# A change to a kernel

A Trainium2 kernel in raw Bass. Each change is traced through the code before it is run; then its result is given, and at the end why.

## The inputs

From the reference program:

~~~python
D_MODEL = 2048
BATCH = 1
SEQ = 512
DEPTH = 1
CHUNK = 64
Q_BLOCK = 128
N_MIXERS = 3
N_HEADS = 4
HEAD_DIM = 256
ATTN_WIDTH = N_HEADS * HEAD_DIM
DIFF_QK_DIM = HEAD_DIM // 2
D_FF = -(-8 * D_MODEL // (3 * 256)) * 256
RMS_EPS = 1e-6
DIFF_EPS = 1e-5
ALIBI_MAX_EXP = 8.0
HI = lax.Precision.HIGHEST
kernel_name = "chunk_causal_hybrid_fox_stickbreak_diffattn"
_drawn_inputs = setup_inputs
def setup_inputs(seed: int = 0) -> dict:
    key = jax.random.key(seed)
    keys = jax.random.split(key, 20)
    D, H, A = D_MODEL, N_HEADS, ATTN_WIDTH
    n_fox = len(range(0, DEPTH, N_MIXERS))
    n_sb = len(range(1, DEPTH, N_MIXERS))
    n_diff = len(range(2, DEPTH, N_MIXERS))
    def nrm(i, shape, scale):
        return jax.random.normal(keys[i], shape, jnp.float32) * scale
    return {
        "x": nrm(0, (BATCH, SEQ, D), 1.0),
        "norm_mix": 1.0 + nrm(1, (DEPTH, D), 0.02),
        "fox_w_in": nrm(2, (n_fox, D, 3 * A + H), D ** -0.5),
        "fox_b_f": 2.0 + nrm(3, (n_fox, H), 0.5),
        "fox_w_out": nrm(4, (n_fox, A, D), A ** -0.5),
        "sb_w_in": nrm(5, (n_sb, D, 3 * A), D ** -0.5),
        "sb_w_out": nrm(6, (n_sb, A, D), A ** -0.5),
        "diff_w_in": nrm(7, (n_diff, D, 3 * A), D ** -0.5),
        "diff_lambda_q1": nrm(8, (n_diff, DIFF_QK_DIM), 0.1),
        "diff_lambda_k1": nrm(9, (n_diff, DIFF_QK_DIM), 0.1),
        "diff_lambda_q2": nrm(10, (n_diff, DIFF_QK_DIM), 0.1),
        "diff_lambda_k2": nrm(11, (n_diff, DIFF_QK_DIM), 0.1),
        "diff_subln": 1.0 + nrm(12, (n_diff, HEAD_DIM), 0.02),
        "diff_w_out": nrm(13, (n_diff, A, D), A ** -0.5),
        "norm_ffn": 1.0 + nrm(14, (DEPTH, D), 0.02),
        "ffn_w_gate_up": nrm(15, (DEPTH, D, 2 * D_FF), D ** -0.5),
        "ffn_w_down": nrm(16, (DEPTH, D_FF, D), D_FF ** -0.5),
        "final_norm": 1.0 + nrm(17, (D,), 0.02),
    }
def setup_inputs(seed=0):
    import zlib
    import numpy as np
    out = dict(_drawn_inputs(seed))
    spreads = {}
    factors = {'norm_mix': 4.331, 'norm_ffn': 4.0, 'final_norm': 2.822}
    for name, (base, spread) in spreads.items():
        noise = np.random.default_rng([zlib.crc32(name.encode()), seed]).standard_normal(out[name].shape)
        drawn = base * np.exp(spread * noise) if base else spread * noise
        out[name] = __import__('jax').numpy.asarray(drawn.astype(out[name].dtype))
    for name, factor in factors.items():
        out[name] = (out[name] * factor).astype(out[name].dtype)
    return out
~~~

## The kernel

This version passes the check below. Parts that the changes do not touch are left out, as marked.

~~~python
from contextlib import ExitStack
import concourse.bass as bass
from concourse import mybir
F32 = mybir.dt.float32
F32R = mybir.dt.float32r
ALU = mybir.AluOpType
ACT = mybir.ActivationFunctionType
AX = mybir.AxisListType.X
P = 128
SLAB = 2048
RAW = 3
RING = 2
# ... lines 13 to 18 left out
class At:
    def __init__(self, off, per=0, i=0):
        assert per % (RAW * RING) == 0
        self.off, self.per, self.i = off, per, i
        self.raw, self.ring = off % RAW, off % RING
    def count(self, more=0):
        return self.per * self.i + (self.off + more)
    def landed(self):
        return (16 * (self.per // RAW)) * self.i + 16 * (self.off // RAW + 1)
    def plus(self, j):
        return At(self.off + j, self.per, self.i)
HALF = 256
QK8 = 8
# ... lines 32 to 38 stand in the diff
class Unit:
    def __init__(self, r, u):
        self.r, self.u = r, u
        self.nth = u - PLAIN if r is None else u
        self.first = 8 + 7 * self.nth if r is None else 7 * u
    def part(self, e):
        return counted(G0_PARTS, G_PARTS, self.r, self.first + e + 1)
    def product(self, e):
        return counted(G0_PARTS, G_PARTS, self.r, self.first + e + 1)
    def sums(self, j):
        return counted(2, 8, self.r, 2 * self.nth + j)
    def added_by_dma(self):
        return 16 if self.r is None else 64 * self.r + 16 * (1 + self.nth + 1)
    def combined(self, j):
        return counted(6, 24, self.r, 6 * self.nth + j)
    def copied(self, j):
        return counted(2, 8, self.r, 2 * self.nth + j)
    def taken(self, j):
        return counted(3, 12, self.r, 3 * self.nth + j)
    def silu_before(self):
        return counted(4, 4, self.r, self.u)
    def acts(self):
        return counted(4, 4, self.r, self.u)
    def next(self):
        return Unit(self.r, self.u + 1)
class Down:
    def __init__(self, r, j):
# ... lines 66 to 72 stand in the diff
        return Down(self.r, self.j + 1)
    def count(self, e):
# ... lines 75 to 80 stand in the diff
        return counted(7, 7, self.r, e)
    def batch(self):
        return 16 if self.r is None else 16 * self.r + 32
LOADS_0 = {("plain", 0): (2, 1), ("plain", 1): (3, 1), ("plain", 2): (4, 1), ("plain", 3): (5, 1),
           ("plain", 4): (0, 1), ("plain", 5): (1, 1), ("plain", 6): (4, 2), ("plain", 7): (5, 2),
           ("B11", 3): (2, 2), ("B12", 3): (3, 2), ("B22", 3): (4, 3), ("B21", 3): (5, 3)}
SLOT_LOADS_0 = (1, 1, 2, 2, 3, 3)
SLOT_LOADS = (2, 2, 2, 2, 4, 4)
SLOTS = {"B11": (0, 2), "B12": (1, 3), "B22": (4, 4), "B21": (5, 5)}
def fox_layer(nc, x, norm_mix, w_in, b_f, w_out, norm_ffn, w_gu, w_down, norm_out, out):
    _, S, D = x.shape
# ... lines 92 to 94 left out
    F = w_down.shape[1]
# ... lines 96 to 100 left out
    G = 4
    GROUPS = F // P // G
    FFN = 3 * G
    SCALE = HD ** -0.5
    FIRST_WO = PER_HEAD * H
    FIRST_FFN = FIRST_WO + 2 * NC
    SLABS = FIRST_FFN + FFN * GROUPS
    TRI = NT * (NT + 1) // 2 * P
    assert S == BANK and ND * P == SLAB and NC == NT == G == 4 and NH == 2 and GROUPS * G * P == F
    assert FIRST_FFN % RING == 0 and SCALE == 2.0 ** -4
# ... lines 111 to 123 left out
    with ExitStack() as ctx:
        def sb(name, shape, dt=F32):
            return ctx.enter_context(nc.sbuf_tensor(name, shape, dt))
        def sem(name):
            return ctx.enter_context(nc.semaphore(name))
# ... lines 129 to 136 left out
        gain_out = placed("gain_out", 56, [P, D])
        scratch = placed("scratch", 104, [P, NT, BANK])
        pack = [placed(f"pack{i}", kb, [P, 1, 8 * HALF]) for i, kb in enumerate((16, 48))]
        down_slot = [placed(f"down_slot{i}", kb, [P, PAIRS, BANK]) for i, kb in enumerate((0, 120, 184, 192, 128, 8))]
        OPERAND_AT = (32, 136, 144, 96, 112, 40, 24)
        operand = [[placed(f"operand{e}_{n}", kb + 4 * part, [P, PAIRS, HALF], F32R) for part, n in enumerate(("hi", "lo"))]
                   for e, kb in enumerate(OPERAND_AT)]
        operand_raw = [placed(f"operand{e}_raw", kb + 4, [P, PAIRS, HALF]) for e, kb in enumerate(OPERAND_AT)]
# ... lines 145 to 191 left out
        pairs = sb("pairs", [P, 2])
# ... lines 193 to 214 left out
        PART_OF = ("B11", "B11", "B11", "B21", "B12", "B22", "B11")
        UNIT_BANKS = ((0, 1, 2, 3), (4, 7, 5, 6))
        def bank_of(at, which):
            return UNIT_BANKS[0 if at.r is None else (at.u + 1) % 2][which]
# ... lines 219 to 225 left out
        def ring(r, part, n):
            at = (n + G0_PARTS) % 2 if r is None else n % 2
            return split[part][:, 0, at * PART:(at + 1) * PART]
        def parts(r, more):
            return counted(G0_PARTS, G_PARTS, r, more)
        def place(r, name, i):
            if (name, i) in LOADS_0 and r is None:
                return LOADS_0[name, i]
            n = SLOTS[name][i % 2]
            before = i - G if r is None else i
            return n, (SLOT_LOADS_0[n] if r is None else 0) + (before // 2 if n < 4 else before) + 1
        def wait_loaded(eng, r, name, i):
            n, nth_load = place(r, name, i)
            eng.wait_ge(part_in[n], 16 * nth_load if r is None else (16 * SLOT_LOADS[n]) * r
                        + 16 * (SLOT_LOADS_0[n] + nth_load))
        EIGHTHS = (0, 3, 4, 5, 2, 6, 7)
# ... lines 242 to 248 stand in the diff
            return down_slot[down_place(dn, name)][:, 0:dn.pairs, :].rearrange("p q n -> p (q n)")
        def wait_down_loaded(eng, dn, name):
            n = down_place(dn, name)
# ... lines 252 to 257 left out
        def down_banks(dn, which):
            first = BANK_PAIRS[(2 * dn.j + which) % 4]
            return ps[:, first:first + 2, :]
        DOWN_SEVEN = ((0, 0, 0, 1), (1, 1, 1, 1), (0, 0, 1, -1), (1, 0, 1, 1), (0, 1, 1, -1), (2, 0, 0, 1), (0, 1, 0, 1))
        def y_pair(dn, e):
            _, half, second, _ = DOWN_SEVEN[e]
            cb = dn.j + 2 * second
            return xres[:, 2 * half:2 * half + 2, cb * BANK:(cb + 1) * BANK]
        def is_last(r):
            return isinstance(r, int) and r == GROUPS - 2
        LAST_UNIT = Unit(GROUPS - 2, G - 1)
        x_in = [sem(f"x_in{i}") for i in range(NT)]
        gain_in = sem("gain_in")
# ... lines 271 to 319 left out
        t_lo = sem("t_lo")
        highs_read = sem("highs_read")
        product = sem("product")
# ... lines 323 to 330 left out
        a_done = sem("a_done")
# ... lines 332 to 345 left out
        d_sum = sem("d_sum")
        d_hi = sem("d_hi")
        d_lo = sem("d_lo")
# ... lines 349 to 354 stand in the diff
        def pad(part):
            return oT[0][:, part * 4:(part + 1) * 4, :].rearrange("p a b -> p (a b)").rearrange(
                "p (k n) -> p k n", n=P)
# ... lines 358 to 380 left out
        def wait_used(eng, at):
# ... lines 382 to 384 left out
            elif n < FIRST_FFN:
                cb, second = divmod(n - FIRST_WO, 2)
                if second:
# ... lines 388 to 395 left out
        def _(sp):
            def load(at, view, source, first=False):
                if not first:
                    sp.wait_ge(lo_ready, at.count(1 - RAW))
# ... lines 400 to 402 left out
            def load_head(h):
                at = At(0, PER_HEAD, h)
                for j in range(PER_HEAD):
                    a = at.plus(j)
                    col = h * HD + ((j // NH) * A + (j % NH) * P)
                    load(a, tile_of(a, P), w_in_v[:, :, bass.ds(col, P)],
                         first=isinstance(h, int) and j < RAW)
            for tb in range(NT):
                sp.dma_start(xres[:, tb, :], x_v[:, tb, :]).then_inc(x_in[tb], 16)
                if tb == 0:
                    sp.dma_start(gain[:], norm_mix.rearrange("a d -> (a d)").partition_broadcast(P)
                                 ).then_inc(gain_in, 16)
# ... lines 415 to 417 left out
            sp.dma_start(bf_all[:], b_f.rearrange("a h -> (a h)").partition_broadcast(P)).then_inc(bf_in, 16)
            load_head(0)
            with sp.Fori(1, H) as h:
# ... lines 421 to 427 left out
            def load_part(r, name, i):
                n, _ = place(r, name, i)
                if name == "plain":
                    up, second, u = i % 4 >= 2, i % 2, 1 + i // 4
                else:
                    up, second, u = name in ("B12", "B22"), name in ("B21", "B22"), i
                col = u * P + up * F if r is None else (G * P) * r + (G * P + u * P + up * F)
                sp.dma_start(slot(n).rearrange("p (k n) -> p k n", n=P),
                             w_gu_v[:, QK8 * second:QK8 * second + QK8, bass.ds(col, P)]).then_inc(part_in[n], 16)
# ... lines 437 to 439 left out
            def load_after(at):
                more = G - at.u - 1 if is_last(at.r) else 2
                if more > 1:
                    sp.wait_ge(t_lo, at.part(4))
                    load_part(at.r, "B12", at.u + 2)
                if at.r is None:
                    store_pack(0, 0, 4)
                elif at.u == 0:
                    store_pack(2 * at.r + 1, 1, 8 * at.r + 8)
                elif at.u == 2:
                    store_pack(2 * at.r + 2, 0, 8 * at.r + 12)
                if more:
                    sp.wait_ge(t_lo, at.part(5))
                    load_part(at.r, "B22", at.u + 1)
                    sp.wait_ge(t_lo, at.part(6))
                    load_part(at.r, "B21", at.u + 1)
                if more > 1:
                    load_part(at.r, "B11", at.u + 2)
            def load_down(dn, name):
                second = name in ("B21", "B22")
                cb = dn.j + (2 if name in ("B12", "B22") else 0)
                n = down_place(dn, name)
                sp.dma_start(down_slot[n][:, 0:dn.pairs, :],
                             w_down_v[:, bass.ds(dn.first_pair, dn.pairs), int(second), cb * BANK:(cb + 1) * BANK]
                             ).then_inc(down_in[n], 16)
            def load_operand(dn, e):
                sp.dma_start(operand_raw[e][:, 0:dn.pairs, :],
                             a_load[:, bass.ds(dn.first_pair, dn.pairs), EIGHTHS[e], :]).then_inc(operand_in[e], 16)
            def load_after_down(dn):
                last = isinstance(dn.r, int) and dn.r == LAST_BATCH
                more = 1 - dn.j if last else 2
                then = dn.next()
                def operands(*es):
                    if dn.j == 1 and more:
                        for e in es:
                            sp.wait_ge(d_product, dn.count(e) + 1)
                            load_operand(then, e)
                operands(0, 1, 2)
                if more:
                    sp.wait_ge(d_lo, dn.count(4) + 1)
                    load_down(then, "B22")
                if more > 1:
                    load_down(then.next(), "B12")
                operands(3, 4)
                if more:
                    sp.wait_ge(d_lo, dn.count(6) + 1)
                    load_down(then, "B21")
                if more > 1:
                    load_down(then.next(), "B11")
                operands(5, 6)
# ... lines 490 to 493 left out
            for n, name, i in ((1, "B11", 3), (2, "B12", 3), (3, "plain", 6), (4, "plain", 7), (6, "B12", 4),
                               (7, "B22", 3), (8, "B21", 3)):
                sp.wait_ge(t_lo, n)
# ... lines 497 to 500 left out
            sp.wait_ge(t_lo, at.part(4))
            load_part(None, "B12", 5)
            store_pack(0, 0, 4)
            sp.wait_ge(t_lo, at.part(5))
            load_part(None, "B22", 4)
            sp.wait_ge(t_lo, at.part(6))
            load_part(None, "B21", 4)
            load_part(None, "B11", 5)
            with sp.Fori(0, GROUPS - 2) as r:
                for u in range(G):
                    load_after(Unit(r, u))
            for u in range(G):
                load_after(Unit(GROUPS - 2, u))
            at, first, second = LAST_UNIT, Down(None, 0), Down(None, 1)
            for which in range(2):
                sp.wait_ge(stored[which], 16 * (GROUPS - which))
            sp.wait_ge(product, at.product(0))
            load_down(first, "B11")
            load_operand(first, 0)
            sp.wait_ge(product, at.product(1))
            load_down(first, "B12")
            load_operand(first, 1)
            sp.wait_ge(product, at.product(2))
# ... lines 524 to 548 stand in the diff
                    sp.dma_start(out_v[:, tb, q * BANK:(q + 1) * BANK], y(tb, q)).then_inc(out_done, 16)
            sp.wait_ge(out_done, 16 * NT * NC)
        @block.gpsimd
        def _(pool):
# ... lines 553 to 572 left out
            for norm in range(2):
                for tb in range(NT):
# ... lines 575 to 578 left out
                    else:
                        pool.wait_ge(sq_done, NT + NT * NC * norm - NT + tb + 1)
                        step(nc.gpsimd.tensor_tensor(out=pairs[:], in0=sumsq[:, tb, 0:2], in1=sumsq[:, tb, 2:4],
                                                     op=ALU.add))
                        step(nc.gpsimd.tensor_tensor(out=v1, in0=pairs[:, 0:1], in1=pairs[:, 1:2], op=ALU.add))
# ... lines 584 to 587 left out
                    if tb == 0:
                        pool.wait_ge(gain_in, 16 * (norm + 1))
# ... lines 590 to 594 left out
            def part_by_dma(at, j, into, other, done):
                if at.r is not None or j:
                    pool.wait_ge(part_turns, counted(2, 8, at.r, 2 * at.nth + j))
# ... lines 598 to 600 left out
            def unit_sums(at):
                pool.wait_ge(t_sum, at.sums(1))
                wait_loaded(pool, at.r, "B22", at.u)
                part_by_dma(at, 0, "B12", "B22", added3)
                pool.wait_ge(t_lo, at.part(2))
                wait_loaded(pool, at.r, "B21", at.u)
                part_by_dma(at, 1, "B11", "B21", added4)
            unit_sums(Unit(None, PLAIN))
            with pool.Fori(0, GROUPS - 2) as r:
                for u in range(G):
                    unit_sums(Unit(r, u))
            for u in range(G):
                unit_sums(Unit(GROUPS - 2, u))
            pool.wait_ge(part_turns, 2 * (GROUPS * G - PLAIN))
            def add_by_dma(dn, i):
                if dn.r is not None or dn.j or i:
                    pool.wait_ge(turns, counted(4, 4, dn.r, 2 * dn.j + i))
                into, other = (("B12", "B22"), ("B11", "B21"))[i]
                if i:
                    pool.wait_ge(d_lo, dn.count(2) + 1)
                else:
                    pool.wait_ge(d_sum, dn.sums(1))
                wait_down_loaded(pool, dn, other)
                nc.gpsimd.tensor_tensor(out=turn_of[:], in0=half[:], in1=half[:], op=ALU.add).then_inc(turns, 1)
                pool.dma_start(down_part(dn, into), down_part(dn, other), accum_op=ALU.add
                               ).then_inc((d_added3, d_added4)[i], 16)
# ... lines 627 to 636 stand in the diff
                    pool.wait_ge(sq_done, squared(q, tile))
                    block_of = y(2 * half_of + tile, cb)
                    nc.gpsimd.tensor_tensor(out=block_of, in0=block_of, in1=gain_out[:, cb * BANK:(cb + 1) * BANK],
                                            op=ALU.mult).then_inc(weighted, 1)
# ... lines 641 to 645 left out
            last = Down(LAST_BATCH, 0)
            add_by_dma(last, 0)
            add_by_dma(last, 1)
            pool.wait_ge(gain_in, 16 * 3)
# ... lines 650 to 652 left out
            add_by_dma(last.next(), 0)
            weigh(3)
            add_by_dma(last.next(), 1)
# ... lines 656 to 669 left out
        def _(act):
            def split_hi(at, first=False):
# ... lines 672 to 674 left out
                nc.scalar.activation(split[0][:, at.ring, :], raw[:, at.raw, :], ACT.Copy).then_inc(hi_ready, 1)
            def take_hT(norm, tb, chunks=range(NC)):
                for q in chunks:
                    act.wait_ge(h_turned, 4 * NT * norm + 4 * tb + q + 1)
                    nc.scalar.activation(turned_to(0, norm, tb, q),
                                         ps[:, turned(norm, tb, q)[0], :].rearrange("p (c t) -> p c t", t=P),
                                         ACT.Copy).then_inc(hT_hi, 1)
            def scale(norm, tb):
                act.wait_ge(rstd_ready, NT * norm + tb + 1)
                for q in range(OWN[norm], NC):
                    if tb:
                        act.wait_ge(h_turned, 4 * NT * norm + 4 * tb + q - 3)
                    nc.scalar.activation(tmp[:, q, :], y(tb, q), ACT.Copy,
# ... lines 688 to 694 left out
            def take_v(h):
                for b in range(2):
                    act.wait_ge(vt_done, 2 * h + (b + 1))
                    nc.scalar.activation(v[0][:, 2 * b:2 * b + 2, :],
                                         ps[:, PVB[b], :].rearrange("p (t d) -> p t d", d=HD),
                                         ACT.Copy).then_inc(v_hi, 1)
            def take_pT(h):
                for b in range(PT_BANKS):
                    act.wait_ge(pt_done, PT_BANKS * h + (b + 1))
                    nc.scalar.activation(pT[0][:, b * BANK:b * BANK + pt_cols[b]], ps[:, SC[b], 0:pt_cols[b]],
                                         ACT.Copy).then_inc(pt_hi, 1)
            def take_o(h):
                for d in range(NH):
                    act.wait_ge(pv_done, NH * h + (d + 1))
                    nc.scalar.activation(oT[0][:, h * NH + d, :], ps[:, PVB[d], :], ACT.Copy).then_inc(o_hi, 1)
            def take_qk(h, at, j):
                wait_used(act, at.plus(j))
                nc.scalar.activation(qk[j // NH][0][:, j % NH, :], ps[:, PROJ[j % 2], :], ACT.Copy,
                                     scale=SCALE if j < NH else 1.0).then_inc(qk_hi, 1)
            def head(at, h, before=None):
                fresh = before is None
                if not fresh:
# ... lines 717 to 720 left out
                if not fresh:
# ... lines 722 to 724 left out
                if not fresh:
# ... lines 726 to 732 left out
                for j in range(VV):
                    wait_used(act, at.plus(QK + j))
                    nc.scalar.activation(vT[:, j, :], ps[:, PROJ[j % 2], :], ACT.Copy).then_inc(v_taken, 1)
# ... lines 736 to 751 left out
            for r in range(4):
                nc.scalar.activation(pad(0)[:, :, r::32], wf[:], ACT.Copy).then_inc(pad_hi, 1)
# ... lines 754 to 783 left out
            act.dma_start(gain[:], norm_ffn.rearrange("a d -> (a d)").partition_broadcast(P)).then_inc(gain_in, 16)
            def square(count, cb, tb, scratch):
                act.wait_ge(added, count)
# ... lines 787 to 808 left out
            def finish(tb):
                act.wait_ge(rstd_ready, NT * 2 + tb + 1)
                for cb, q in ((2, 0), (3, 4)):
                    act.wait_ge(weighted, (8 if q else 0) + tb + 1)
                    nc.scalar.activation(y(tb, cb), y(tb, cb), ACT.Copy,
                                         scale=rstd[:, tb:tb + 1]).then_inc(out_act, 1)
            def part_hi(r, n, source):
                if r is None and n < 2:
                    wait_used(act, At(FIRST_FFN))
                else:
                    act.wait_ge(highs_read, parts(r, n - 1))
                    act.wait_ge(t_lo, parts(r, n - 1))
                nc.scalar.activation(ring(r, 0, n), source, ACT.Copy).then_inc(t_hi, 1)
# ... lines 822 to 824 left out
            def sum_hi(at, e):
                if e == 4:
                    act.wait_ge(added3, at.added_by_dma())
                elif e == 6:
                    act.wait_ge(added4, at.added_by_dma())
                else:
                    act.wait_ge(t_sum, at.sums(e))
                part_hi(at.r, at.first + e, slot(place(at.r, PART_OF[e], at.u)[0]))
            def copy_first(at):
                act.wait_ge(product, at.product(0))
                if at.r is None:
                    act.wait_ge(a_done, PLAIN)
                else:
                    act.wait_ge(combined, at.combined(-5))
                nc.scalar.activation(ps[:, bank_of(at, 3), :], ps[:, bank_of(at, 0), :],
                                     ACT.Copy).then_inc(q_copied, 1)
            def copy_second(at):
                act.wait_ge(product, at.product(1))
                if at.r is not None:
                    act.wait_ge(combined, at.combined(-2))
                nc.scalar.activation(qq[:], ps[:, bank_of(at, 1), :], ACT.Copy).then_inc(q_copied, 1)
            def take_left(out, bank):
                nc.scalar.activation(out, ps[:, bank, 0:HALF], ACT.Copy).then_inc(x_taken, 1)
            def take_gate_before(at):
                act.wait_ge(product, at.product(-1))
# ... lines 850 to 853 left out
            def copy_plain(f, source):
                act.wait_ge(a_done, f + 1)
                nc.scalar.activation(pack[f // 2][:, 0, (0, 6 * HALF, 0)[f]:(0, 6 * HALF, 0)[f] + S], source,
                                     ACT.Copy).then_inc(a_copied, 1)
            def unit(at):
                end = is_last(at.r) and at.u == G - 1
                if at.r is not None:
# ... lines 861 to 863 left out
                if at.r is not None:
# ... lines 865 to 868 left out
                plain_hi(at.r, at.first + 3, "B21", at.u)
# ... lines 870 to 872 left out
                act.wait_ge(product, at.product(3))
                act.wait_ge(a_done, at.acts())
# ... lines 875 to 878 left out
                act.wait_ge(product, at.product(5))
                take_left(cc[:, 0:HALF], bank_of(at, 2))
                if end:
                    down_hi(Down(None, 0), 0)
                    split_operand(Down(None, 0), 0)
                else:
                    sum_hi(at.next(), 1)
            def down_hi(dn, e):
                if e in (1, 2):
                    act.wait_ge(d_sum, dn.sums(e))
                elif e == 4:
                    act.wait_ge(d_added3, dn.added_by_dma())
                elif e == 6:
# ... lines 892 to 894 left out
                if dn.r is None and dn.j == 0 and e < 2:
                    act.wait_ge(product, LAST_UNIT.product((5, 6)[e]))
                else:
                    act.wait_ge(d_highs, dn.count(e) - 1)
                    act.wait_ge(d_lo, dn.count(e) - 1)
                nc.scalar.activation(down_ring(dn, 0, e), down_part(dn, DOWN_OF[e]), ACT.Copy).then_inc(d_hi, 1)
            def split_operand(dn, e):
# ... lines 902 to 913 stand in the diff
                                         accum_out=sumsq[:, tb, cb:cb + 1]).then_inc(sq_done, 1)
            def down(dn):
                last = isinstance(dn.r, int) and dn.r == LAST_BATCH
                end = last and dn.j == 1
                then = dn.next()
                def operands_of(batch, e):
# ... lines 920 to 925 stand in the diff
                operands_of(now, 6)
                down_hi(dn, 4)
                operands_of(later, 0)
                down_hi(dn, 5)
                operands_of(later, 1)
                if last:
                    square_y(4 * dn.j)
                down_hi(dn, 6)
                operands_of(later, 2)
                if last:
                    square_y(4 * dn.j + 1)
                if not end:
                    down_hi(then, 0)
                    operands_of(later, 3)
                    if last:
                        square_y(4 * dn.j + 2)
                    down_hi(then, 1)
                    operands_of(later, 4)
                if last and not end:
                    square_y(4 * dn.j + 3)
            def sum_piece(i):
                c = slice(i * S, (i + 1) * S)
                act.wait_ge(s_sum, 6 * i + 3)
                nc.scalar.activation(S1[0][:, c], sy[:], ACT.Copy).then_inc(s_hi, 1)
                act.wait_ge(s_sum, 6 * i + 5)
                nc.scalar.activation(S2[0][:, c], sy[:], ACT.Copy).then_inc(s_hi, 1)
                act.wait_ge(s_sum, 6 * i + 6)
                act.wait_ge(s_lo, 3 * i + 2)
                nc.scalar.activation(S3[0][:, c], qq[:], ACT.Copy).then_inc(s_hi, 1)
            def fourth_piece(i):
# ... lines 956 to 958 left out
                nc.scalar.activation(S4[0][:, i * S:(i + 1) * S], qq[:], ACT.Copy).then_inc(s_hi, 1)
# ... lines 960 to 971 left out
            act.wait_ge(product, 2)
# ... lines 973 to 976 left out
            act.wait_ge(product, 6)
# ... lines 978 to 980 left out
            act.wait_ge(product, 8)
# ... lines 982 to 984 left out
            with act.Fori(0, GROUPS - 2) as r:
                for u in range(G):
                    unit(Unit(r, u))
            for u in range(G):
                unit(Unit(GROUPS - 2, u))
            first = Down(None, 0)
            split_operand(first, 1)
            take_gate_before(LAST_UNIT.next())
            gate_before(LAST_UNIT.next())
# ... lines 994 to 1007 stand in the diff
            square_y(7)
            finish(2)
            finish(3)
        @block.vector
        def _(dve):
            def split_lo(at):
                dve.wait_ge(hi_ready, at.count(1))
# ... lines 1015 to 1024 left out
            def normalise(norm, tb):
                dve.wait_ge(rstd_ready, NT * norm + tb + 1)
                if tb == 0:
                    dve.wait_ge(gain_in, 16 * (norm + 1))
# ... lines 1029 to 1070 left out
            def head(at, h, head_col, before=None):
                fresh = before is None
                if not fresh:
# ... lines 1074 to 1079 left out
                if not fresh:
# ... lines 1081 to 1083 left out
                if not fresh:
# ... lines 1085 to 1087 left out
                if not fresh:
# ... lines 1089 to 1150 left out
            def add(count, cb, bank, tb):
                dve.wait_ge(y_done, count)
# ... lines 1153 to 1176 left out
            def finish(tb):
                dve.wait_ge(rstd_ready, NT * 2 + tb + 1)
                dve.wait_ge(gain_in, 16 * 3)
                nc.vector.scalar_tensor_tensor(y(tb, 1), y(tb, 1), rstd[:, tb:tb + 1], gain_out[:, BANK:2 * BANK],
# ... lines 1181 to 1184 left out
            def part_lo(r, n, source):
                dve.wait_ge(t_hi, parts(r, n + 1))
                if r is None and n < 2:
                    wait_used(dve, At(FIRST_FFN))
                else:
                    dve.wait_ge(product, parts(r, n - 1))
                nc.vector.tensor_tensor(ring(r, 1, n), source, f32(ring(r, 0, n)), ALU.subtract).then_inc(t_lo, 1)
# ... lines 1192 to 1198 left out
            def first_sum(at):
                dve.wait_ge(t_lo, at.part(0))
                wait_loaded(dve, at.r, "B12", at.u)
                sum_of(at, "B11", "B12")
            def second_sum(at):
                dve.wait_ge(t_lo, at.part(1))
# ... lines 1205 to 1215 left out
            def plain_out(f, into):
                dve.wait_ge(silu_done, f + 1)
                if f:
                    dve.wait_ge(product, 4 * f)
                else:
                    wait_used(dve, At(FIRST_FFN + 1))
                nc.vector.tensor_tensor(into, ps[:, GU[f % 2][1], :], into, ALU.mult).then_inc(a_done, 1)
# ... lines 1223 to 1228 left out
                packed(which, 2, 0, 1, ALU.subtract)
            def second_of_pair(which, steps):
                packed(which, 3, 1, 7, ALU.subtract)
                dve.wait_ge(pack_step, steps + 2)
# ... lines 1233 to 1239 stand in the diff
                if not odd:
                    dve.wait_ge(stored[which], 16 * at.r + 16)
# ... lines 1242 to 1247 stand in the diff
                else:
                    first_of_pair(which, 0)
            def unit(at):
                end = is_last(at.r) and at.u == G - 1
                unit_lo(at, 1)
                second_sum(at)
                if at.r is not None:
                    gate_right_before(at)
                    unit_lo(at, 2)
                    act_before(at)
                else:
# ... lines 1259 to 1261 left out
                    second_of_pair(0, 0)
                    unit_lo(at, 2)
                unit_lo(at, 3)
                if at.r is None:
                    dve.wait_ge(a_copied, 3)
                    first_of_pair(1, 4)
                dve.wait_ge(product, at.product(2))
# ... lines 1269 to 1274 left out
                dve.wait_ge(product, at.product(4))
                combine(qq[:], qq[:], bank(at, 0), ALU.subtract)
                unit_lo(at, 6)
                dve.wait_ge(a_done, at.acts())
                dve.wait_ge(combined, at.combined(3))
                combine(cc[:, HALF:S], qq[:, 0:HALF], qq[:, HALF:S], ALU.add)
                if not end:
                    unit_lo(at.next(), 0)
                    first_sum(at.next())
                dve.wait_ge(x_taken, at.taken(2))
                add_right(cc[:, 0:HALF], bank_of(at, 2))
                if end:
                    down_lo(Down(None, 0), 0)
                    operand_low(Down(None, 0), 0)
            def down_lo(dn, e):
                dve.wait_ge(d_hi, dn.count(e) + 1)
                if dn.r is None and dn.j == 0 and e < 2:
                    dve.wait_ge(product, LAST_UNIT.product((5, 6)[e]))
                else:
                    dve.wait_ge(d_product, dn.count(e) - 1)
                nc.vector.tensor_tensor(down_ring(dn, 1, e), down_part(dn, DOWN_OF[e]), f32(down_ring(dn, 0, e)),
                                        ALU.subtract).then_inc(d_lo, 1)
            def down_sum(dn, i):
                other = ("B12", "B22")[i]
                wait_down_loaded(dve, dn, other)
                dve.wait_ge(d_lo, dn.count(i) + 1)
                x1 = down_part(dn, "B11")
                nc.vector.tensor_tensor(x1, x1, down_part(dn, other), ALU.add).then_inc(d_sum, 1)
            def operand_low(dn, e):
                dve.wait_ge(operand_hi, dn.operands(e) + 1)
                nc.vector.tensor_tensor(operand[e][1][:, 0:dn.pairs, :], operand_raw[e][:, 0:dn.pairs, :],
                                        f32(operand[e][0][:, 0:dn.pairs, :]), ALU.subtract).then_inc(operand_lo, 1)
            def add_y(dn, e, tiles=slice(0, 2)):
# ... lines 1308 to 1314 stand in the diff
            def down(dn):
                last = isinstance(dn.r, int) and dn.r == LAST_BATCH
                end = last and dn.j == 1
                then = dn.next()
                def operands_of(batch, e):
                    if batch is not None:
                        operand_low(batch, e)
                now, later = dn if dn.j == 0 else None, then if dn.j == 1 and not last else None
# ... lines 1323 to 1329 stand in the diff
                down_lo(dn, 3)
                operands_of(now, 6)
                add_y(dn, 2)
                down_lo(dn, 4)
                operands_of(later, 0)
                add_y(dn, 3)
                down_lo(dn, 5)
                operands_of(later, 1)
                add_y(dn, 4)
                down_lo(dn, 6)
                operands_of(later, 2)
                add_y(dn, 5)
                if not end:
                    down_lo(then, 0)
                    down_sum(then, 0)
                    operands_of(later, 3)
                    add_y(dn, 6)
            def step(out, in0, in1, op):
                nc.vector.tensor_tensor(out, in0, in1, op).then_inc(s_sum, 1)
            def low(out, source, hi, count):
                dve.wait_ge(s_hi, count)
# ... lines 1351 to 1404 left out
            with dve.Fori(0, GROUPS - 2) as r:
                for u in range(G):
                    unit(Unit(r, u))
            for u in range(G):
                unit(Unit(GROUPS - 2, u))
            first = Down(None, 0)
# ... lines 1411 to 1426 stand in the diff
            finish(1)
            add_y(last, 6, slice(1, 2))
            finish(2)
            finish(3)
        @block.tensor
        def _(pe):
# ... lines 1433 to 1451 left out
            def project(at, bank, tokens=ALL, tiles=range(ND)):
                pe.wait_ge(lo_ready, at.count(1))
# ... lines 1454 to 1495 left out
            def head(at, h, before=None):
                fresh = before is None
                if not fresh:
# ... lines 1499 to 1506 left out
                if not fresh:
# ... lines 1508 to 1552 left out
            pe.wait_ge(lo_ready, wo.count(2))
# ... lines 1554 to 1567 left out
            def half(cb, part, tb):
                pe.wait_ge(lo_ready, wo.plus(2 * cb + part).count(1))
# ... lines 1570 to 1574 left out
                elif tb == NT - 1:
# ... lines 1576 to 1587 left out
            def early(at, bank, h, tiles=range(ND)):
                pe.wait_ge(lo_ready, at.count(1))
# ... lines 1590 to 1592 left out
            def plain_part(n, bank, second):
# ... lines 1594 to 1596 left out
                if n == 6:
                    pe.wait_ge(a_done, 1)
                out = ps[:, bank, :].rearrange("p (h t) -> p h t", t=HALF)
                for k in range(QK8):
                    for part in range(2):
                        ins = nc.tensor.matmul(out, ring(None, 0, n)[:, k * P:(k + 1) * P], h_ffn[part][:, :, QK8 * second + k, :],
                                               start=second == 0 and k == 0 and part == 0, stop=False)
                ins.then_inc(highs_read, 1)
                pe.wait_ge(t_lo, n + 1)
                for k in range(QK8):
                    ins = nc.tensor.matmul(out, ring(None, 1, n)[:, k * P:(k + 1) * P], h_ffn[0][:, :, QK8 * second + k, :],
                                           start=False, stop=second == 1 and k == QK8 - 1)
                ins.then_inc(product, 1)
            def half_product(at, e):
# ... lines 1611 to 1619 left out
                pe.wait_ge(t_lo, at.part(e))
# ... lines 1621 to 1624 left out
                ins.then_inc(product, 1)
            def unit(at):
                first = at.r is None
# ... lines 1628 to 1632 left out
                if first:
                    pe.wait_ge(a_done, 2)
# ... lines 1635 to 1642 left out
                    pe.wait_ge(s_lo, 16)
                half_product(at, 5)
                pe.wait_ge(combined, at.combined(3))
                half_product(at, 6)
# ... lines 1647 to 1660 stand in the diff
                            for part in parts_of_s:
                                ins = nc.tensor.matmul(
                                    banks[:, tile, :], operand[e][part][:, i, tile * P:(tile + 1) * P],
                                    down_ring(dn, part_of_t, e)[:, i * BANK:(i + 1) * BANK],
                                    start=fresh and not part_of_t and i == 0 and part == 0,
                                    stop=ends and i == dn.pairs - 1, skip_group_check=True)
                    return ins
                if by_tile:
                    pe.wait_ge(d_lo, dn.count(e) + 1)
                    for tile in range(2):
                        passes(0, range(2), [tile], False)
                        passes(1, range(1), [tile], True).then_inc(d_product, 1)
                    return
                passes(0, range(2), range(2), False).then_inc(d_highs, 1)
                pe.wait_ge(d_lo, dn.count(e) + 1)
                passes(1, range(1), range(2), True).then_inc(d_product, 1)
# ... lines 1677 to 1688 left out
            with pe.Fori(0, GROUPS - 2) as r:
                for u in range(G):
                    unit(Unit(r, u))
            for u in range(G):
                unit(Unit(GROUPS - 2, u))
# ... lines 1694 to 1703 stand in the diff
_INS = ["x", "norm_mix", "fox_w_in", "fox_b_f", "fox_w_out", "norm_ffn", "ffn_w_gate_up", "ffn_w_down", "final_norm"]
def kernel(**inputs):
    import numpy as _np
    import concourse.bacc as _bacc
# ... lines 1708 to 1720 left out
~~~

## The check

Each version is built for the chip and then run in the instruction-level simulator with its race detector on. The run must end, and the outputs must be finite and agree with the reference within bounds. A version can fail by a data race, a semaphore race, a deadlock, NaN or inf, wrong values, a read of memory that it has not written, or a refusal by the build. The simulator fills memory that was never written with NaN and refuses most reads of bytes that still belong to an earlier tile.

## Change 1, to the kernel above

~~~diff
--- before.py
+++ after.py
@@ -32,7 +32,8 @@
 PART = 1024
 PLAIN = 3
 G0_PARTS, G_PARTS = 15, 28
-PAIRS_0, PAIRS = 2, 4
+PAIRS_0, PAIRS, PAIRS_LAST = 3, 4, 3
+LAST_BATCH = 4
 SEVENS = 14
 def counted(first, per, r, more):
     return more if r is None else per * r + (first + more)
@@ -66,7 +67,7 @@
         if j == 2:
             r, j = 0 if r is None else r + 1, 0
         self.r, self.j = r, j
-        self.pairs = PAIRS_0 if r is None else PAIRS
+        self.pairs = PAIRS_0 if r is None else PAIRS_LAST if isinstance(r, int) and r == LAST_BATCH else PAIRS
         self.width = self.pairs * BANK
         self.first_pair = 0 if r is None else PAIRS * r + PAIRS_0
     def next(self):
@@ -75,6 +76,10 @@
         return counted(SEVENS, SEVENS, self.r, 7 * self.j + e)
     def sums(self, i):
         return counted(4, 4, self.r, 2 * self.j + i)
+    def adds(self, i):
+        return counted(12, 12, self.r, 6 * self.j + i)
+    def seeded(self):
+        return counted(2, 2, self.r, self.j + 1)
     def added_by_dma(self):
         return 16 * (self.j + 1) if self.r is None else 32 * self.r + (32 + 16 * (self.j + 1))
     def operands(self, e):
@@ -242,7 +247,7 @@
         DOWN_SLOTS = {"B11": (0, 2), "B12": (1, 3), "B22": (4, 4), "B21": (5, 5)}
         DOWN_OF = ("B11", "B11", "B11", "B22", "B12", "B21", "B11")
         BANK_PAIRS = (4, 6, 0, 2)
-        LAST_BATCH = (GROUPS * G // 2 - PAIRS_0) // PAIRS - 1
+        assert PAIRS_0 + PAIRS * LAST_BATCH + PAIRS_LAST == GROUPS * G // 2
         def down_place(dn, name):
             return DOWN_SLOTS[name][dn.j]
         def down_part(dn, name):
@@ -349,6 +354,7 @@
         d_highs = sem("d_highs")
         d_product = sem("d_product")
         y_added = sem("y_added")
+        d_seeded = sem("d_seeded")
         block = ctx.enter_context(nc.Block())
         def tmp_row(tb):
             return tmp[:, :, :].rearrange("p a b -> p (a b)")[:, p_at[tb]:p_at[tb] + (tb + 1) * P]
@@ -524,25 +530,25 @@
             load_down(first, "B22")
             load_operand(first, 2)
             load_operand(first, 3)
-            sp.wait_ge(product, at.product(4))
+            sp.wait_ge(product, at.product(3))
+            load_down(first, "B21")
+            sp.wait_ge(t_lo, at.part(6))
+            load_operand(first, 4)
+            load_operand(first, 5)
+            sp.wait_ge(product, at.product(6))
+            load_operand(first, 6)
             load_down(second, "B11")
             load_down(second, "B12")
-            sp.wait_ge(product, at.product(5))
-            load_down(first, "B21")
-            load_operand(first, 5)
-            sp.wait_ge(t_lo, at.part(6))
-            load_operand(first, 4)
-            sp.wait_ge(product, at.product(6))
-            load_operand(first, 6)
+            load_after_down(first)
             store_pack(GROUPS * G // 2 - 1, 1, 4 * (GROUPS * G // 2))
+            load_after_down(second)
             sp.wait_ge(stored[1], 16 * GROUPS)
-            load_after_down(first)
-            load_after_down(second)
-            with sp.Fori(0, LAST_BATCH) as r:
+            with sp.Fori(0, LAST_BATCH - 1) as r:
                 for j in range(2):
                     load_after_down(Down(r, j))
-            for j in range(2):
-                load_after_down(Down(LAST_BATCH, j))
+            for r in (LAST_BATCH - 1, LAST_BATCH):
+                for j in range(2):
+                    load_after_down(Down(r, j))
             for tb in range(NT):
                 for q, ready, count in ((2, out_act, 1), (1, out_dve, 1), (0, out_dve, 2), (3, out_act, 2)):
                     sp.wait_ge(ready, 2 * tb + count)
@@ -627,10 +633,13 @@
             for j in range(2):
                 for i in range(2):
                     add_by_dma(Down(None, j), i)
-            with pool.Fori(0, LAST_BATCH) as r:
+            with pool.Fori(0, LAST_BATCH - 1) as r:
                 for j in range(2):
                     for i in range(2):
                         add_by_dma(Down(r, j), i)
+            for j in range(2):
+                for i in range(2):
+                    add_by_dma(Down(LAST_BATCH - 1, j), i)
             def weigh(q):
                 half_of, cb = COMPLETE[q]
                 for tile in range(2):
@@ -902,12 +911,19 @@
                 act.wait_ge(operand_in[e], dn.batch())
                 nc.scalar.activation(operand[e][0][:, 0:dn.pairs, :], operand_raw[e][:, 0:dn.pairs, :],
                                      ACT.Copy).then_inc(operand_hi, 1)
+            def seed(dn):
+                act.wait_ge(d_product, dn.count(0) + 1)
+                if dn.r is None and dn.j == 0:
+                    act.wait_ge(a_done, GROUPS * G)
+                else:
+                    act.wait_ge(y_added, dn.adds(0))
+                nc.scalar.activation(down_banks(dn, 2), down_banks(dn, 0), ACT.Copy).then_inc(d_seeded, 1)
             def square_y(q):
                 half_of, cb = COMPLETE[q]
                 dn = Down(LAST_BATCH, q // 4)
                 for tile in range(2):
                     tb = 2 * half_of + tile
-                    act.wait_ge(y_added, dn.count(3 + q % 4) + 1 + (tile if q == 7 else 0))
+                    act.wait_ge(y_added, dn.adds(3 + q % 4) + (tile if q == 7 else 0))
                     if q:
                         act.wait_ge(sq_done, squared(q, tile) - NT)
                     nc.scalar.activation(scratch[:, tb, :], y(tb, cb), ACT.Square,
@@ -920,6 +936,7 @@
                     if batch is not None:
                         split_operand(batch, e)
                 now, later = dn if dn.j == 0 else None, then if dn.j == 1 and not last else None
+                seed(dn)
                 down_hi(dn, 2)
                 operands_of(now, 5)
                 down_hi(dn, 3)
@@ -994,14 +1011,15 @@
             down_hi(first, 1)
             for e in range(2, 5):
                 split_operand(first, e)
-            act.dma_start(gain_out[:], norm_out.partition_broadcast(P)).then_inc(gain_in, 16)
             for j in range(2):
                 down(Down(None, j))
-            with act.Fori(0, LAST_BATCH) as r:
+            with act.Fori(0, LAST_BATCH - 1) as r:
                 for j in range(2):
                     down(Down(r, j))
-            for j in range(2):
-                down(Down(LAST_BATCH, j))
+            act.dma_start(gain_out[:], norm_out.partition_broadcast(P)).then_inc(gain_in, 16)
+            for r in (LAST_BATCH - 1, LAST_BATCH):
+                for j in range(2):
+                    down(Down(r, j))
             square_y(6)
             finish(0)
             finish(1)
@@ -1233,7 +1251,7 @@
                 packed(which, 4, 3, 0, ALU.subtract)
                 dve.wait_ge(pack_step, steps + 3)
                 packed(which, 5, 4, 6, ALU.add)
-            def act_before(at):
+            def act_before(at, sums=True):
                 which = ((at.u - 1) % G) // 2
                 odd = at.u % 2 == 0
                 at_pair = 6 * HALF if odd else 0
@@ -1242,6 +1260,8 @@
                 dve.wait_ge(silu_done, at.silu_before())
                 nc.vector.tensor_tensor(pack[which][:, 0, at_pair:at_pair + S], ga[:], cc[:],
                                         ALU.mult).then_inc(a_done, 1)
+                if not sums:
+                    return
                 dve.wait_ge(a_done, at.acts())
                 if odd:
                     second_of_pair(which, 8 * at.r + (4 if at.u == 0 else 8 if at.u == 2 else 12))
@@ -1308,7 +1328,7 @@
                 which, _, _, sign = DOWN_SEVEN[e]
                 dve.wait_ge(d_product, dn.count(e) + 1 + (tiles == slice(1, 2)))
                 if e == 3:
-                    dve.wait_ge(y_added, dn.count(e))
+                    dve.wait_ge(y_added, dn.adds(2))
                 part = y_pair(dn, e)[:, tiles, :]
                 nc.vector.tensor_tensor(part, part, down_banks(dn, which)[:, tiles, :],
                                         ALU.add if sign > 0 else ALU.subtract).then_inc(y_added, 1)
@@ -1323,7 +1343,6 @@
                 down_lo(dn, 1)
                 operands_of(now, 4)
                 down_sum(dn, 1)
-                add_y(dn, 0)
                 down_lo(dn, 2)
                 operands_of(now, 5)
                 add_y(dn, 1)
@@ -1411,16 +1430,19 @@
             down_sum(first, 0)
             operand_low(first, 1)
             gate_right_before(LAST_UNIT.next())
-            act_before(LAST_UNIT.next())
+            act_before(LAST_UNIT.next(), sums=False)
             for e in range(2, 4):
                 operand_low(first, e)
-            for j in range(2):
-                down(Down(None, j))
-            with dve.Fori(0, LAST_BATCH) as r:
+            down(first)
+            dve.wait_ge(a_done, GROUPS * G)
+            second_of_pair(1, 4 * (GROUPS * G // 2) - 4)
+            down(Down(None, 1))
+            with dve.Fori(0, LAST_BATCH - 1) as r:
                 for j in range(2):
                     down(Down(r, j))
-            for j in range(2):
-                down(Down(LAST_BATCH, j))
+            for r in (LAST_BATCH - 1, LAST_BATCH):
+                for j in range(2):
+                    down(Down(r, j))
             last = Down(LAST_BATCH, 1)
             finish(0)
             add_y(last, 6, slice(0, 1))
@@ -1647,14 +1669,14 @@
             def down_product(dn, e, by_tile=False):
                 which = DOWN_SEVEN[e][0]
                 banks = down_banks(dn, which)
-                fresh = e in (0, 1, 5)
+                fresh = e < 2
                 if dn.j == 0:
                     pe.wait_ge(operand_lo, dn.operands(e) + 1)
                 pe.wait_ge(d_hi, dn.count(e) + 1)
-                if e == 5 and dn.r is None and dn.j == 0:
-                    pe.wait_ge(a_done, GROUPS * G)
-                if dn.r is not None or dn.j or e > 1:
-                    pe.wait_ge(y_added, dn.count((-1, 0, 1, 2, 3, 0, 5)[e]))
+                if e == 2 or e == 5:
+                    pe.wait_ge(d_seeded, dn.seeded())
+                elif dn.r is not None or dn.j or e > 1:
+                    pe.wait_ge(y_added, dn.adds((-1, 0, 0, 1, 2, 0, 4)[e]))
                 def passes(part_of_t, parts_of_s, tiles, ends):
                     for i in range(dn.pairs):
                         for tile in tiles:
@@ -1694,10 +1716,13 @@
             for j in range(2):
                 for e in range(7):
                     down_product(Down(None, j), e)
-            with pe.Fori(0, LAST_BATCH) as r:
+            with pe.Fori(0, LAST_BATCH - 1) as r:
                 for j in range(2):
                     for e in range(7):
                         down_product(Down(r, j), e)
+            for j in range(2):
+                for e in range(7):
+                    down_product(Down(LAST_BATCH - 1, j), e)
             for j in range(2):
                 for e in range(7):
                     down_product(Down(LAST_BATCH, j), e, by_tile=j == 1 and e == 6)
~~~

### Trace

1. Hunks in order.
   - Constants: `PAIRS_0` 2→3, new `PAIRS_LAST` 3, `LAST_BATCH = 4`. `Down.pairs` follows. New counters are `adds` (6 per Down) and `seeded` (1 per Down).
   - New semaphore `d_seeded`.
   - SP: reordered loads around the last unit, a later `store_pack` and `stored[1]` wait, loop shortened to 3 trips with batch 3 peeled. Pool, ACT, DVE and PE are peeled likewise.
   - ACT: `seed` copies one PSUM bank pair to another, `square_y` counts change, the `gain_out` load moves later.
   - DVE: `act_before(..., sums=False)`, later `second_of_pair`, `add_y(dn, 0)` removed, `add_y` e=3 count changed.
   - PE: `fresh = e < 2`, and new waits.

2. Batch arithmetic. D_FF = 22·256 = 5632, so F/P = 44, GROUPS = 11 and there are 22 pairs. 3 + 4·4 + 3 = 22, so the assert holds. `first_pair` is 0, 3, 7, 11, 15, 19, and 19 + 3 = 22. Does a symbolic r ever need width 3? The loops run r = 0..2, whose furthest `then.next()` is batch 3 with 4 pairs. Batch 3 is a Python int, so its `next()` gives 4 and 3 pairs. No width is mistaken.

3. The algebra. `DOWN_SEVEN` e=0 and e=5 both target half 0, second 0. Before, y(0,0) took M0, then M5 from bank `which` 2. Now `seed` copies M0 into `which` 2, e=5 runs with start false, and one `add_y` takes M0+M5. The other sums still gather in `which` 0 (e=0,2,4,6) and `which` 1 (e=1,3). The values agree.

4. Will e=5 accumulate, given that ACT writes never set written bits? The Trainium skill's PSUM page says a matmul without first_mm adds only where an earlier matmul left the bit set.
   - Banks for `which` 2: j=0 gives `BANK_PAIRS[2]` = 0,1; j=1 gives 4,5.
   - At j=1, banks 4,5 were written whole by e=0 at j=0 (512 columns per tile, started). At later j=0, banks 0,1 were written whole by e=0 of the preceding j=1.
   - At the first Down, the last unit is u=3, `UNIT_BANKS[0]` = 0,1,2,3. Products 0 and 1 wrote banks 0 and 1, and `copy_first` and `copy_second` read those banks at full width.
   - `half_product`'s flags are left out. The printed full-width reads support bits set across both banks, so the seed is added to.

5. PSUM ordering. `seed` waits `d_product` ≥ count(0)+1, then `a_done` ≥ 44 for the first, else `y_added` ≥ adds(0).
   - First: `a_done` 44 comes from `act_before`, after the DVE gate reads, and M0's completion follows the last unit on PE. Banks 0,1 are free.
   - Second (j=1): adds(0) = 6, so e=6's read of banks 4,5 is over before they are overwritten.
   - PE e=0 waits adds(-1) = 5, past e=5's read of banks 0,1. e=1 waits 6. e=2 and e=5 wait `seeded()`: 1, 2, then 2r+2+j+1. e=3 waits adds(1), e=4 adds(2), e=6 adds(4), each being the last reader of its bank.
   - During a seed on 4,5→0,1, PE may run e=1 on 6,7 and DVE may read 6,7. No bank is shared.

6. Could the seed close a cycle? ACT reaches `seed(dn)` after `down_hi` 0 and 1 of that Down. DVE's `down_lo(dn,0)` and previous `add_y(6)` come earlier on DVE than anything needing `d_hi` 3. PE e=2 needs `d_hi` 3 and the seed, both next on ACT. `add_y(1)` sits before `down_lo(3)`, and e=3 needs only adds(1). In batch 4, `square_y` waits adds 3..6, fed by `add_y` already ahead. No cycle appears.

7. Counts. For e=3, `add_y` waits adds(2), so e=2, on the same y pair, is done. `square_y` q=7 waits adds(6), then +1, matching the two split increments. `seed` reads fp32 PSUM and writes fp32 PSUM on ACT, which is legal and of the same kind as `copy_first`.

8. SP's early loads. `down_slot5` is at KB 8 and operand 5 at 40; they formerly waited product(5), now product(3) and `t_lo` part(6). Is that too early? `part_lo` for part 6 waits product ≥ `parts(r, n-1)`, which is product(4). The occupants' placements are left out. The printed products put B21 plain at e=3, which pairs with one quadrant of the token operand. With 0 and 32 freed at product(0), 8 and 40 are consistent with that quadrant's high and low parts, last read by product 3. No printed line contradicts it.

9. Width 1536 in the ring. `down_hi(first, 0)` waits product(5) only, while FFN part 6 (n odd) sits in `split[..][:, 0, 1024:2048]` until product(6). Does down e=0 now run past 1024 into it? `down_ring` is left out. If e=0 used slab 0, this would race. The wait pair (5, 6) for e = 0, 1 also fits e=0 in slab 1 and e=1 in slab 0, where only slab 0 needs product(6). Full batches need 2048 columns, one slab each, so slabs alternate; which is first is unseen. This stays the open risk, not a finding.

10. Second B11 and B12 now load at product(6), later than product(4). Their 6 KiB is within the 8 KiB slots.

11. Delayed pack. Original steps for Unit(9,4) were 8·9+12 = 84, and now 4·22−4 = 84. `store_pack` waits 88, after DVE runs `second_of_pair`. KB 48–56 is touched by no listed `down_slot` or operand. DVE does not wait on the store in `down(first)`, so SP running `load_after_down(first)` first is safe. Pair 21 is needed only by batch 4, whose operands load after `stored[1]` ≥ 176. The loads for `load_after_down(second)` cover pairs 3..6, long stored.

12. `gain_out` at KB 56–64 loads later, still before its `gain_in` ≥ 48 readers. ACT's batches before batch 4 need nothing from it, so it cannot stall them.

13. Forecast. No printed line yields a failure. The riskiest new access is the seed into the `which` 2 banks, closed by `act.wait_ge(y_added, dn.adds(0))` (or `a_done` 44) and by PE's `d_seeded` wait. The residual doubt is the unseen ring slab for the wider first batch. A pass is the likelier result.

Verdict before the run: it passes the check (chance of passing: 74 in 100).

### Result

The version passed the check. It also gave the right result on a Trainium2 chip.

## Why change 1 passed

A near version deadlocked:

~~~text
DeadlockException: Deadlock detected!
simulate(): machine quiescent with 19 timeline(s) still parked — deadlock:
  Core 0: DVE waits for an instruction of its own.
  The program has branches, so an instruction said to be still to come may never run.
  Core 0: DVE is stuck at I-3590 (TensorTensor, kernel.py:1244): pack_step (Sem174) is 86 and must be >= 87. DVE I-3590 (TensorTensor, kernel.py:1244) would add 1, but DVE is stuck at it; 1 more instruction would add to it.
  Core 0: PE is stuck at I-7451 (Matmult, kernel.py:1683): d_lo (Sem201) is 8 and must be >= 9. DVE I-3595 (TensorTensor, kerne
~~~

From that version to this one:

~~~diff
--- before.py
+++ after.py
@@ -1435,5 +1435,6 @@
                 operand_low(first, e)
             down(first)
-            second_of_pair(1, 4 * (GROUPS * G // 2) - 3)
+            dve.wait_ge(a_done, GROUPS * G)
+            second_of_pair(1, 4 * (GROUPS * G // 2) - 4)
             down(Down(None, 1))
             with dve.Fori(0, LAST_BATCH - 1) as r:
~~~

The easiest place to break was the delayed last pack. `act_before(LAST_UNIT.next(), sums=False)` now returns early, so `second_of_pair` gets its base count by hand instead of from `8 * at.r + 12`, which is 8·9 + 12 = 84 for Unit(9, 4).

The line `second_of_pair(1, 4 * (GROUPS * G // 2) - 4)` gives the same base: 4·22 − 4 = 84. Four increments per pair fit `store_pack(..., 4 * (GROUPS * G // 2))`, which waits for 88. `first_of_pair` leaves `pack_step` at 85 and the first packed step makes it 86, so the wait for `steps + 2` = 86 is met. The next step makes 87 and meets `steps + 3`; the last makes 88.

The near version passed 85, so the same wait asked for 87. Its message says `pack_step` "is 86 and must be >= 87", and that the only increments left come from the stuck DVE instruction and one more. PE's wait for `d_lo` 9 follows: seven come from `first`, the eighth from `down_lo(then, 0)`, and the ninth only from `down(Down(None, 1))`, which DVE runs afterwards. The rule, from code and message: a wait must not count increments that its own engine issues later.

The near version also lacked the `a_done` wait before the pack; what that alone would do is not run.

The trace in hindsight. The forecast was right. Step 11 decided it: it recounted the moved base as 84 both ways, and the near version's 85 is the deadlock. It did not follow the inner waits 86 and 87, nor speak of the added `a_done` wait.

Steps 4, 5 and 7 recount correctly against `BANK_PAIRS`, `DOWN_SEVEN` and `adds`. Step 4 inferred the written bits because `half_product`'s flags are left out. Step 8 guessed which earlier data the reused slots held. Step 9 left `down_ring` open. The simulator pass shows no race or wrong value in these three places, and the chip gave the right result.

To carry over. When a block of chained semaphore steps is moved and its base count is rewritten by hand, recompute the base from the old expression and step the semaphore through each inner wait. A base one too high makes the engine wait for its own later increment.
